# A change to a kernel

A Trainium2 kernel in raw Bass. Each change is traced through the code before it is run; then its result is given, and at the end why.

## The inputs

From the reference program:

~~~python
D_MODEL = 2048
BATCH = 1
SEQ = 512
DEPTH = 1
HEAD_DIM = 64
DIFF_HEADS = D_MODEL // 4 // (2 * HEAD_DIM)
FOX_HEADS = D_MODEL // 4 // HEAD_DIM
NSA_HEADS = D_MODEL // 2 // HEAD_DIM
NSA_GROUPS = 4
NSA_HPG = NSA_HEADS // NSA_GROUPS
CMP_BLOCK = 32
CMP_STRIDE = 16
CMP_HIDDEN = 256
SEL_BLOCK = 64
SEL_TOPK = 16
WINDOW = 512
QBLK = 128
NUM_BUCKETS = 32
MAX_DISTANCE = 128
N_GROUPS = 8
EXPERTS_PER_GROUP = 8
N_EXPERTS = N_GROUPS * EXPERTS_PER_GROUP
TOP_K_EXPERTS = 2
D_EXPERT = D_MODEL // 8
MOE_CHUNK = 128
RMS_EPS = 1e-6
NEG_INF = -1e30
SEL_FORCE = 1e4
D_IN = sum(SPLIT_SIZES)
D_MIX = DIFF_HEADS * 2 * HEAD_DIM + FOX_HEADS * HEAD_DIM + NSA_HEADS * HEAD_DIM
kernel_name = "hybrid_diff_fox_nsa_hmoe"
_drawn_inputs = setup_inputs
def setup_inputs(seed: int = 0) -> dict:
    key = jax.random.key(seed)
    ks = jax.random.split(key, 24)
    def nrm(k, shape, scale):
        return jax.random.normal(k, shape, jnp.float32) * scale
    return {
        "x": nrm(ks[0], (BATCH, SEQ, D_MODEL), 1.0),
        "ln1": 1.0 + nrm(ks[1], (DEPTH, D_MODEL), 0.02),
        "w_in": nrm(ks[2], (DEPTH, D_MODEL, D_IN), D_MODEL ** -0.5),
        "diff_lambda": nrm(ks[3], (DEPTH, 4, HEAD_DIM), 0.1),
        "diff_subln": 1.0 + nrm(ks[4], (DEPTH, 2 * HEAD_DIM), 0.02),
        "fox_bf": 1.0 + 3.0 * jax.random.uniform(ks[5], (DEPTH, FOX_HEADS), jnp.float32),
        "cmp_pos_k": nrm(ks[6], (DEPTH, CMP_BLOCK, HEAD_DIM), 0.1),
        "cmp_w1_k": nrm(ks[7], (DEPTH, CMP_BLOCK * HEAD_DIM, CMP_HIDDEN), (CMP_BLOCK * HEAD_DIM) ** -0.5),
        "cmp_w2_k": nrm(ks[8], (DEPTH, CMP_HIDDEN, HEAD_DIM), CMP_HIDDEN ** -0.5),
        "cmp_pos_v": nrm(ks[9], (DEPTH, CMP_BLOCK, HEAD_DIM), 0.1),
        "cmp_w1_v": nrm(ks[10], (DEPTH, CMP_BLOCK * HEAD_DIM, CMP_HIDDEN), (CMP_BLOCK * HEAD_DIM) ** -0.5),
        "cmp_w2_v": nrm(ks[11], (DEPTH, CMP_HIDDEN, HEAD_DIM), CMP_HIDDEN ** -0.5),
        "t5_table": nrm(ks[12], (NUM_BUCKETS, DIFF_HEADS + NSA_HEADS), 0.5),
        "w_out": nrm(ks[13], (DEPTH, D_MIX, D_MODEL), D_MIX ** -0.5),
        "ln2": 1.0 + nrm(ks[14], (DEPTH, D_MODEL), 0.02),
        "router_group_w": nrm(ks[15], (DEPTH, D_MODEL, N_GROUPS), D_MODEL ** -0.5),
        "router_group_b": nrm(ks[16], (DEPTH, N_GROUPS), 0.01),
        "router_expert_w": nrm(ks[17], (DEPTH, D_MODEL, N_EXPERTS), D_MODEL ** -0.5),
        "router_expert_b": nrm(ks[18], (DEPTH, N_EXPERTS), 0.01),
        "w_gate": nrm(ks[19], (DEPTH, N_EXPERTS, D_MODEL, D_EXPERT), D_MODEL ** -0.5),
        "w_up": nrm(ks[20], (DEPTH, N_EXPERTS, D_MODEL, D_EXPERT), D_MODEL ** -0.5),
        "w_down": nrm(ks[21], (DEPTH, N_EXPERTS, D_EXPERT, D_MODEL), D_EXPERT ** -0.5),
        "ln_f": 1.0 + nrm(ks[22], (D_MODEL,), 0.02),
    }
def setup_inputs(seed=0):
    import zlib
    import numpy as np
    out = dict(_drawn_inputs(seed))
    spreads = {}
    factors = {'diff_lambda': 8.0,
     'diff_subln': 13.616,
     'cmp_pos_k': 42.181,
     'router_group_b': 16.552,
     'router_expert_b': 27.818,
     'ln_f': 7.974,
     'cmp_w1_k': 2.998,
     'cmp_w2_k': 2.75,
     'cmp_pos_v': 4.65,
     'ln2': 5.193}
    for name, (base, spread) in spreads.items():
        noise = np.random.default_rng([zlib.crc32(name.encode()), seed]).standard_normal(out[name].shape)
        drawn = base * np.exp(spread * noise) if base else spread * noise
        out[name] = __import__('jax').numpy.asarray(drawn.astype(out[name].dtype))
    for name, factor in factors.items():
        out[name] = (out[name] * factor).astype(out[name].dtype)
    return out
~~~

## The kernel

This version passes the check below. Parts that the changes do not touch are left out, as marked.

~~~python
import math
from contextlib import ExitStack
import numpy as np
import concourse.bass as bass
from concourse import mybir
F32 = mybir.dt.float32
F32R = mybir.dt.float32r
BF16 = mybir.dt.bfloat16
I32 = mybir.dt.int32
U32 = mybir.dt.uint32
ALU = mybir.AluOpType
ACT = mybir.ActivationFunctionType
AX_X = mybir.AxisListType.X
P = 128
D = 2048
T = 512
NT = T // P
KT = D // P
HD = 64
# ... lines 20 to 33 left out
N_GROUPS = 8
PER_GROUP = 8
E_ALL = N_GROUPS * PER_GROUP
D_EXPERT = D // 8
EPS = 1e-6
# ... lines 39 to 65 left out
STEPS = {"diff": DIFF_STEPS, "fox": FOX_STEPS, "nsa": NSA_STEPS}
UNITS = 4
assert DIFF_HEADS == UNITS and FOX_HEADS == 2 * UNITS and GROUPS == UNITS
HEADS = [(kind, u) for kind in ("diff", "fox", "nsa") for u in range(UNITS)]
ALL = [(g, kind, HEADS[g][1], pr, qb) for g in range(len(HEADS)) for kind, pr, qb in STEPS[HEADS[g][0]]]
START = [[step[0] for step in ALL].index(g) for g in range(len(HEADS))] + [len(ALL)]
FOX0, NSA0 = START[UNITS], START[2 * UNITS]
LOOK = 3
# ... lines 74 to 110 left out
def fillings():
    out = [([], []) for _ in range(len(ALL))]
    for g in range(len(HEADS) - 1):
        lo, hi = max(START[g] - LOOK, 0), START[g + 1] - LOOK
        slots = [(n, half) for n in range(lo, hi) for half in range(2 if len(STEPS[HEADS[g][0]]) == NT else 1)]
# ... lines 116 to 123 left out
        slots = slots[:-1]
# ... lines 125 to 146 left out
def split_parts():
    places = [(n, half) for n in range(len(ALL)) for half in range(2)]
    begins, ends = {}, {}
    for z, (n, half) in enumerate(places):
        for tile, lo, hi, _ in FILL[n][half]:
# ... lines 152 to 156 left out
    for i in range(SPLIT_V, ALL_TILES):
        window = [z for z in range(ends[i - 2] + 1, begins[i]) if places[z][0] < NSA0 or places[z][1] == 1]
# ... lines 159 to 164 left out
CAP = 64
PASSES = T // CAP
PER = PER_GROUP
SLOTS = 6
CHUNKS = 3 * E_ALL
ONCE = (SLOTS, SLOTS + 1)
HALF = PER // 2 * CAP
BANK_ORDER = (0, 2, 1, 3)
assert 2 * CAP == P and CHUNKS % SLOTS == 0 and PER % 2 == 0
def slot_of(n):
    return None if n in ONCE else n if n < SLOTS else (n - len(ONCE)) % SLOTS
def loads_before(n):
    return sum(slot_of(i) == slot_of(n) for i in range(n))
# ... lines 178 to 228 left out
        if not all(isinstance(x, int) for x in counts):
# ... lines 230 to 237 left out
def hybrid_block_moe_kernel(nc, x_in, ln1, w_in, diff_lambda, diff_subln, fox_bf, cmp_pos_k, cmp_w1_k,
# ... lines 239 to 241 left out
    with ExitStack() as ctx:
# ... lines 243 to 251 left out
        KB = 256
        X0, HT0, MIX0, RING0, AT0, END = 0, 32 * KB, 64 * KB, 96 * KB, 128 * KB, 188 * KB
        arena, rounded = {}, {}
        for name, a, b in (("x", X0, HT0), ("ht", HT0, MIX0), ("mix", MIX0, RING0), ("ring", RING0, AT0), ("at", AT0, END)):
            place = -(-nc.sbuf_base // 32) * 32
            arena[a, b] = sb(f"{name}_region", [P, b - a])
            rounded[a, b] = nc.alloc_sbuf_tensor_at(f"{name}_rounded", [P, b - a], F32R, offset=place)
        def region(at, *shape, memory=arena):
            n = int(np.prod(shape))
            (a, whole), = [(a, t) for (a, b), t in memory.items() if a <= at and at + n <= b]
            flat = whole[:, at - a:at - a + n]
            if len(shape) == 1:
                return flat
            names = "abcd"[:len(shape)]
            return flat.rearrange(f"p ({' '.join(names)}) -> p {' '.join(names)}",
                                  **{k: v for k, v in zip(names[1:], shape[1:])})
# ... lines 268 to 294 left out
        chunk = [region(a, D_EXPERT * KT) for a in (AT0 + 12 * KB, AT0 + 28 * KB, AT0 + 44 * KB, X0, X0 + 16 * KB, RING0)]
# ... lines 296 to 303 stand in the diff
        y_sb = region(RING0 + 24 * KB, 2, T)
        pick = region(RING0 + 28 * KB, PER * CAP, memory=rounded)
# ... lines 306 to 358 left out
        ln2_sb = tiny(KT)
        ss4 = tiny(NT)
        fms = tiny(1)
# ... lines 362 to 366 left out
        row_rstd = tiny(N_GROUPS)
# ... lines 368 to 386 left out
        top1, top2 = tops[:, 0], tops[:, 1]
        marks = region(AT0 + 7 * KB + 3 * KB // 4, 2, NT, 2 * E_ALL)
        e_log = region(RING0 + 24 * KB, NT, E_ALL)
        cand = region(RING0 + 25 * KB, NT, E_ALL)
# ... lines 391 to 394 left out
        banks = psum("banks", [P, 8, T])
        S = banks[:, 0:4, :].rearrange("p (a b) t -> p a b t", a=2)
        PT = banks[:, 4:6, :]
        O = banks[:, 6, :].rearrange("p (a b c) -> p a b c", a=2, b=2)
        PJ = banks[:, 7, :]
        acc = banks[:, 0:4, :]
        first_banks = (banks[:, 6, :], PJ, banks[:, 2, :], banks[:, 3, :])
        later_banks = (banks[:, 6, :], PT[:, 0, :], PT[:, 1, :])
        whole_banks = (banks[:, 6, :], PJ, PT[:, 0, :], PT[:, 1, :])
        def ends_all(c, g, e8):
            return isinstance(c, int) and isinstance(g, int) and (g, e8) == (N_GROUPS - 1, PER - 1)
        def begins_all(c, g):
            return isinstance(c, int) and isinstance(g, int) and g == 0
        unit0 = {FIRST[0] + 1: S[:, 0, 0, :], FIRST[0] + 2: S[:, 1, 0, :]}
        lam_tmp = sb("lam_tmp", [P, 2, HD])
        g_tmp = sb("g_tmp", [P, 6, NT, N_GROUPS])
        r_tmp = sb("r_tmp", [P, 12, NT])
        revi = sb("revi", [P, E_ALL])
# ... lines 413 to 458 left out
        g_copied, xg_in, out_landed = sem("g_copied"), [sem(f"xg_in{b}") for b in range(2)], sem("out_landed")
        split_a, split_v, own_slots, pick_ready, picked = (sem("split_a"), sem("split_v"), sem("own_slots"),
                                                           sem("pick_ready"), sem("picked"))
        xT_a, xT_v = sem("xT_a"), sem("xT_v")
        ex_in = [sem(f"ex_in{s}") for s in range(SLOTS)]
        piece_in, tail_in = [sem(f"piece_in{k}") for k in range(4)], [sem(f"tail_in{m}") for m in range(2)]
        half_down, first_spread = sem("half_down"), sem("first_spread")
# ... lines 466 to 468 left out
        y_a, y_v, spread_built, spread_done = sem("y_a"), sem("y_v"), sem("spread_built"), sem("spread_done")
        acc_added, acc_squared, f_sum, f_ms, f_root, f_rec, f_out = (
            sem("acc_added"), sem("acc_squared"), sem("f_sum"), sem("f_ms"), sem("f_root"), sem("f_rec"), sem("f_out"))
# ... lines 472 to 495 left out
        def _(sp):
            for t in range(NT):
                sp.dma_start(x_first[:, t, :], x_rows[:, t, :]).then_inc(x_in_sem[t], 16)
                if t == 0:
                    sp.dma_start(ln1_row, row_to_all(ln1, 0, D)).then_inc(ln1_in, 16)
# ... lines 501 to 592 left out
            for n in range(2, SLOTS):
                load_chunk(n)
# ... lines 595 to 600 stand in the diff
            sp.wait_ge(logits_ready, 1)
            sp.dma_start(second_up, up_rows[:, 2, :]).then_inc(once_in[1], 16)
            for n in range(SLOTS + len(ONCE), CHUNKS - 3):
                chunk_used(n)
                load_chunk(n)
                if n == 15:
                    sp.wait_ge(gu_done, 3)
                    sp.dma_start(lnf_sb, row_to_all(ln_f, 0, D)).then_inc(lnf_in, 16)
# ... lines 609 to 643 left out
        def _(pool):
# ... lines 645 to 670 left out
            def gather(c, g, i, b):
                pool.wait_ge(idx_ready, c + 1)
                pool.wait_ge(out_landed, 16 * (c * N_GROUPS + g - 1) if not isinstance(g, int) or g > 0 else 16 * N_GROUPS * c)
                fence(c, g)
                nc.gpsimd.tensor_copy(g_idx[b][:], idx_i[:, bass.ds(g, 1)]).then_inc(g_copied, 1)
                pool.wait_ge(g_copied, c * N_GROUPS + g + 1)
                fence(c, g)
                pool.indirect_dma_start(
                    xg[b], None, x2_dram, bass.IndirectOffsetOnAxis(ap=g_idx[b][:].bitcast(U32), axis=0),
                    bounds_check=T - 1, oob_is_err=False).then_inc(xg_in[b], 16)
# ... lines 681 to 706 left out
        def _(pe):
            mm = nc.tensor.matmul
# ... lines 709 to 739 left out
            def turn(n, width=P):
# ... lines 741 to 793 left out
            def scores(n):
# ... lines 795 to 801 left out
                for half in range(2):
                    rows = slice(half * HD, (half + 1) * HD)
                    cols = slice(qb * P, (qb + 1) * P)
# ... lines 805 to 812 left out
                if kind == "both":
                    W = (qb + 1) * P
                    for win in range(2):
                        for half in range(2):
                            rows = slice(half * HD, (half + 1) * HD)
# ... lines 818 to 831 left out
            def values(n):
# ... lines 833 to 846 left out
                else:
# ... lines 848 to 850 left out
                    for j, (part, kb) in enumerate(blocks):
                        for half in range(2):
                            rows = slice(half * HD, (half + 1) * HD)
                            cols = {"fox": rows, "slc": slice(0, HD), "win": slice(HD, P)}[part]
# ... lines 855 to 987 left out
            for t in range(NT):
                for i in range(t + 1):
                    ins = mm(PT[:, 1, t * E_ALL:(t + 1) * E_ALL], before_b[:] if i == t else ones_b[:],
                             chosen[:, i, :], start=i == 0, stop=i == t)
            for i in range(NT):
                ins = mm(PT[:, 0, 0:E_ALL], ones_b[:], chosen[:, i, :], start=i == 0, stop=i == NT - 1)
# ... lines 994 to 997 left out
            def pick_half(h):
                pe.wait_ge(pick_ready, 1)
                pe.wait_ge(idx_ready, 1)
                if h:
                    pe.wait_ge(gu_done, 3)
                    pe.wait_ge(y_a, 3)
# ... lines 1004 to 1038 stand in the diff
                if isinstance(c, int):
                    n = 3 * (g * PER + e8) + kind
                    if n in ONCE:
                        pe.wait_ge(once_in[kind], 32 - 16 * kind)
                        parts = second_gate if kind == 0 else (second_up[:, 0:D], second_up[:, D:])
# ... lines 1044 to 1050 left out
            def spread_rows(c, g, e8):
                e = c * E_ALL + g * PER + e8
                pe.wait_ge(y_a, e + 1)
                if not ends_all(c, g, e8):
                    pe.wait_ge(y_v, e + 1)
                pe.wait_ge(spread_built, e + 1)
                if e8 == 0:
                    pe.wait_ge(acc_added, (c * N_GROUPS + g) * NT)
                fence(c, g)
                for m in range(2):
                    if m == 1 and ends_all(c, g, e8):
                        pe.wait_ge(y_v, e + 1)
                    for side in range(2):
                        rows = slice(side * CAP, (side + 1) * CAP)
                        ins = mm(acc[:, 2 * side + m, :], spread[e8 % 2][rows, :], y_sb[rows, m, :],
                                 start=e8 == 0, stop=e8 == PER - 1)
# ... lines 1067 to 1078 stand in the diff
                    pe.wait_ge(xT_a, 16)
                    pe.wait_ge(xT_v, 16)
# ... lines 1081 to 1086 stand in the diff
                    mm(PJ[0:CAP, 0:D_EXPERT], x, gate[j], start=j == 0, stop=j == KT - 1)
                    ins = mm(PJ[CAP:2 * CAP, 0:D_EXPERT], x, up[j], start=j == 0, stop=j == KT - 1)
                ins.then_inc(gu_done, 1)
                if marks_after:
# ... lines 1091 to 1096 stand in the diff
                fence(c, g)
                for j in range(2):
# ... lines 1099 to 1102 left out
                if e8 == PER // 2 - 1 and begins_all(c, g):
                    pe.wait_ge(xT_a, 16)
                    pe.wait_ge(xT_v, 16)
# ... lines 1106 to 1109 left out
                for m in range(2):
                    if ends_all(c, g, e8):
                        pe.wait_ge(tail_in[m], 16)
                    for j in range(2):
                        for side in range(2):
                            ins = mm(PT[side * CAP:(side + 1) * CAP, m, :], hidT[:, j, :],
                                     down[:, j, (2 * side + m) * T:(2 * side + m + 1) * T],
                                     start=j == 0, stop=j == 1)
# ... lines 1118 to 1133 stand in the diff
                with pe.Fori(1, PASSES + 1) as c:
# ... lines 1135 to 1145 stand in the diff
        def _(act):
            fn = nc.scalar.activation
# ... lines 1148 to 1151 left out
            def round_tile(n):
# ... lines 1153 to 1156 left out
                fn(w_high[n % 2][:, :, 0:width], ring[n % RING][:, :, 0:width], ACT.Copy).then_inc(w_rounded, 1)
# ... lines 1158 to 1160 left out
            def round_rows(t):
                for j in range(4):
                    g = 4 * t + j
                    act.wait_ge(hT_transposed, g + 1)
                    fn(hT_high[:, 4 * j:4 * j + 4, t * P:(t + 1) * P],
                       S[:, g // 2 % 2, g % 2, :].rearrange("p (a b) -> p a b", a=4), ACT.Copy).then_inc(hT_rounded, 1)
# ... lines 1167 to 1177 left out
            def take_out(n):
                g, name, _ = COLUMNS[n]
                if name == "misc":
                    act.wait_ge(projected, n + 1)
                    fn(turning[0:MISC, :], PJ[0:MISC, :], ACT.Copy).then_inc(staged_a, 1)
# ... lines 1183 to 1187 left out
                if name == "v":
                    fn(turning, PJ[:], ACT.Copy).then_inc(staged_a, 1)
# ... lines 1190 to 1198 left out
            def take_turned(n):
# ... lines 1200 to 1203 left out
                fn(v_live[g % 3].rearrange("p t n -> p (t n)"), PJ[:], ACT.Copy).then_inc(staged_a, 1)
# ... lines 1205 to 1209 left out
            fn(strip_sb[0:T5_HEADS, :], Oflat[0:T5_HEADS, 0:STRIP], ACT.Copy, scale=-1.0).then_inc(strip_copied, 1)
# ... lines 1211 to 1218 left out
            fn(fg[:].rearrange("p t n -> p (t n)"), PJ[:, 0:NT * MISC], ACT.Copy).then_inc(staged_a, 1)
            act.wait_ge(staged_a, 2)
            fn(gates, fg[:, :, FOX_HEADS:], ACT.Exp, scale=-1.0).then_inc(g_exp, 1)
# ... lines 1222 to 1225 left out
            fn(fz[:, 1], fz[:, 1], ACT.Exp, scale=-1.0).then_inc(f_exp, 1)
# ... lines 1227 to 1237 left out
            fn(negc_sb[0:FOX_HEADS, :], PT[0:FOX_HEADS, 1, :], ACT.Copy, scale=-1.0).then_inc(cum_copied_a, 1)
            act.wait_ge(gelu_in, 1)
            fn(gl_a, gl_a, ACT.Tanh, scale=math.sqrt(2 / math.pi)).then_inc(gelu_tanh, 1)
# ... lines 1241 to 1264 left out
            def copy_pT(n):
# ... lines 1266 to 1268 left out
                fn(cmp_pT if kind == "cmp" else pT[:, 0, 0:w], PT[:, 0, 0:w], ACT.Copy).then_inc(pT_copied_a, 1)
# ... lines 1270 to 1276 left out
            def out_copy(n):
                g, kind, u, pr, qb = ALL[n]
                cols = slice(qb * P, (qb + 1) * P)
# ... lines 1280 to 1289 left out
            def round_mix(c):
                act.wait_ge(out_done, OUTS[START[4 * c] if c < 3 else ALL_STEPS])
                fn(mixT_high_r[:, 4 * c:4 * c + 4, :], mixT[:, 4 * c:4 * c + 4, :], ACT.Copy).then_inc(mix_high, 1)
# ... lines 1293 to 1313 left out
            for u, bank in enumerate((PT[:, 0, :], PT[:, 1, :], PJ[:], Oflat)):
                act.wait_ge(diff_turned, u + 1)
                fn(mixT_high_r[:, u, :], bank, ACT.Copy).then_inc(diff_high, 1)
# ... lines 1317 to 1343 left out
            fn(g_tmp[:, 1], g_tmp[:, 0], ACT.Exp).then_inc(g_exped, 1)
# ... lines 1345 to 1353 stand in the diff
                    act.wait_ge(picked, (c * N_GROUPS + g) * KT + (KT + j + 1))
                    fn(xT[:, :, j, :], place[j % 4].rearrange("p (h s) -> p h s", h=2), ACT.Copy, scale=ln2_sb[:, j:j + 1])\
                        .then_inc(xT_a, 1)
            def copy_half(h):
                place = first_banks if h == 0 else later_banks
                for j in range(0, KT, 2):
                    act.wait_ge(picked, h * KT + j + 1)
                    fn(xT[:, h, j, :], place[j % len(place)][:, 0:HALF], ACT.Copy, scale=ln2_sb[:, j:j + 1]).then_inc(xT_a, 1)
            def square_rows(c, g, b):
                done = c * N_GROUPS + g
                for n, q in enumerate(BANK_ORDER):
                    act.wait_ge(acc_added, done * NT + (n + 1))
                    fn(squared2[:, q, :], xg[b][:, q * T:(q + 1) * T], ACT.Square, accum_out=ss4[:, q:q + 1]).then_inc(acc_squared, 1)
                act.wait_ge(f_ms, done + 1)
                fn(fms, fms, ACT.Sqrt).then_inc(f_root, 1)
            def expert(c, g, e8):
                e = c * E_ALL + g * PER + e8
                act.wait_ge(gu_done, e + 1)
                act.wait_ge(hid_done, e)
                fn(silu[0:CAP, :], PJ[0:CAP, 0:D_EXPERT], ACT.Silu).then_inc(silu_done, 1)
                if e8 == PER // 2 - 1 and begins_all(c, g):
                    copy_half(1)
                if ends_all(c, g, e8):
# ... lines 1377 to 1391 stand in the diff
            act.wait_ge(e_diff, 1)
# ... lines 1393 to 1399 stand in the diff
                with act.Fori(1, PASSES + 1) as c:
                    act.wait_ge(idx_ready, c + 1)
# ... lines 1402 to 1414 stand in the diff
        def _(dve):
# ... lines 1416 to 1420 left out
            def inverse_rms(t, count):
                v.tensor_scalar(ss[:, t:t + 1], ss[:, t:t + 1], 1.0 / D, EPS, ALU.mult, ALU.add).then_inc(ms_ready, 1)
                dve.wait_ge(root_ready, count)
                return v.reciprocal(rstd[:, t:t + 1], ss[:, t:t + 1])
            def low_rows(t):
                for j in range(4):
                    g = 4 * t + j
                    dve.wait_ge(hT_rounded, g + 1)
                    cols = (slice(None), slice(4 * j, 4 * j + 4), slice(t * P, (t + 1) * P))
                    v.tensor_tensor(hT_low[cols], S[:, g // 2 % 2, g % 2, :].rearrange("p (a b) -> p a b", a=4),
                                    hT_high[cols].bitcast(F32), ALU.subtract).then_inc(hT_copied, 1)
# ... lines 1432 to 1443 left out
            v.tensor_reduce(lam2, lam_tmp[:], AX_X, ALU.add).then_inc(lam_ready, 1)
# ... lines 1445 to 1462 left out
            v.scalar_tensor_tensor(fz[:, 2], fz[:, 0], 0.0, fz[:, 1], ALU.min, ALU.subtract).then_inc(logf_ready, 1)
# ... lines 1464 to 1510 left out
            def row_max(n):
# ... lines 1512 to 1521 left out
                if kind == "cmp":
# ... lines 1523 to 1525 left out
                    v.tensor_tensor(sc, sc, bcast(cmx, 3, CMP_PAD), ALU.subtract).then_inc(max_ready, 1)
                    return
                if kind == "fox":
# ... lines 1529 to 1536 left out
                    v.tensor_reduce(nmx[:, par, :], S[:, par, :, 0:W], AX_X, ALU.max, negate=True).then_inc(max_ready, 1)
# ... lines 1538 to 1619 left out
            def add_part(n):
# ... lines 1621 to 1626 left out
                xs = x_sb[:, t, m * T:(m + 1) * T]
                v.tensor_tensor(xs, xs, PJ[:], ALU.add).then_inc(part_added, 1)
# ... lines 1629 to 1631 left out
            for n in range(ALL_STEPS):
# ... lines 1633 to 1646 left out
                if n == NSA0 - 1:
                    v.tensor_scalar(dss, dss, 1.0 / (2 * HD), EPS, ALU.mult, ALU.add).then_inc(ms_ready, 1)
# ... lines 1649 to 1661 left out
            def add_out(m, t):
                dve.wait_ge(wo_ready, NT * m + t + 1)
                xs = x_sb[:, t, m * T:(m + 1) * T]
                v.tensor_tensor(xs, xs, S[:, t // 2, t % 2, :], ALU.add).then_inc(wo_added, 1)
            for m in range(NT):
                if m == NT - 2:
                    dve.wait_ge(rw_in, 32)
                    v.tensor_tensor(rw_sb, rw_sb, bcast(ln2_sb, 2, N_GROUPS + E_ALL), ALU.mult).then_inc(rw_ready, 1)
                for t in range(NT):
                    add_out(m, t)
            for t in range(NT):
                dve.wait_ge(row2_sum, NT * (NT - 1) + t + 1)
                link(v.tensor_reduce(ss[:, t:t + 1], ss2[:, t:t + 1, :], AX_X, ALU.add))
                v.tensor_scalar(ss[:, t:t + 1], ss[:, t:t + 1], 1.0 / D, EPS, ALU.mult, ALU.add).then_inc(ms_ready, 1)
# ... lines 1676 to 1678 left out
            R = N_GROUPS + E_ALL
            link(v.tensor_tensor(logits, PJ[:, 0:NT * R].rearrange("p (t r) -> p t r", t=NT), bcast(rstd, 2, R), ALU.mult))
# ... lines 1681 to 1694 stand in the diff
            v.tensor_tensor(placed[:, :, N_GROUPS:], g_hot, bcast(rstd, 2, N_GROUPS), ALU.mult)
            link(v.tensor_scalar(g_tmp[:, 4], g_hot, -2.0 * NEG, NEG, ALU.mult, ALU.add))
            link(v.tensor_tensor(e_log.rearrange("p t (g e) -> p t g e", g=N_GROUPS),
                                 e_all.rearrange("p t (g e) -> p t g e", g=N_GROUPS),
                                 bcast(g_tmp[:, 4], 3, PER_GROUP), ALU.min))
            dve.wait_ge(cums_ready, 1)
            link(v.tensor_tensor(g_tmp[:, 5], g_hot, acc[:, 3, 0:NT * N_GROUPS].rearrange("p (t g) -> p t g", t=NT), ALU.mult))
# ... lines 1702 to 1715 stand in the diff
            def split_low(c, g, i, b, q):
# ... lines 1717 to 1725 stand in the diff
                dve.wait_ge(own_slots, done + 1)
                v.tensor_tensor(pick.rearrange("p (e s) -> p e s", e=PER), bcast(iota, 1, PER), bcast(group_slots, 2, CAP),
# ... lines 1728 to 1731 left out
            link(v.tensor_scalar(slot_of_row, acc[:, 0, 0:E_ALL], -1.0, None, ALU.add))
            build_pick(0, 0)
            for q in range(4):
                split_low(0, 0, 0, 0, q)
            def copy_picked(c, g, first):
                place = first_banks if first else whole_banks
                for j in range(1, KT, 2):
                    dve.wait_ge(picked, (c * N_GROUPS + g) * KT + (KT + j + 1))
                    v.tensor_scalar(xT[:, :, j, :], place[j % 4].rearrange("p (h s) -> p h s", h=2), ln2_sb[:, j:j + 1], None,
                                    ALU.mult).then_inc(xT_v, 1)
            def copy_half(h):
                place = first_banks if h == 0 else later_banks
                for j in range(1, KT, 2):
                    dve.wait_ge(picked, h * KT + j + 1)
                    v.tensor_scalar(xT[:, h, j, :], place[j % len(place)][:, 0:HALF], ln2_sb[:, j:j + 1], None, ALU.mult)\
                        .then_inc(xT_v, 1)
            copy_half(0)
            link(v.tensor_tensor(cand2, tops, bcast(ranks, 1, 2), ALU.mult))
            link(v.tensor_reduce(rank_f[:], cand2, AX_X, ALU.add))
            v.tensor_tensor(slot_hot, bcast(bcast(iota, 1, NT), 1, 2), bcast(rank_f[:], 3, CAP), ALU.is_equal)
            dve.wait_ge(g_exped, 1)
            link(v.tensor_reduce(g_sum, g_tmp[:, 1], AX_X, ALU.add))
# ... lines 1754 to 1762 left out
            link(v.tensor_reduce(p_g[:, 0:1], PT[:, 0, 0:E_ALL], AX_X, ALU.max))
            link(v.scalar_tensor_tensor(p_g[:, 0:1], p_g[:, 1:2], -float(P - CAP), p_g[:, 0:1], ALU.add, ALU.max))
            v.tensor_copy(most_i[:], p_g[:, 0:1]).then_inc(most_ready, 1)
            def take_marks(c):
# ... lines 1767 to 1777 stand in the diff
                dve.wait_ge(silu_done, e + 1)
                dve.wait_ge(hid_transposed, e)
                v.tensor_tensor(hid[0:CAP, :], silu[0:CAP, :], PJ[CAP:2 * CAP, 0:D_EXPERT], ALU.mult).then_inc(hid_done, 1)
                if e8 == PER // 2 - 1 and begins_all(c, g):
                    copy_half(1)
# ... lines 1783 to 1802 stand in the diff
                v.reciprocal(frstd, fms).then_inc(f_rec, 1)
                if begins_all(c, g):
                    dve.wait_ge(lnf_in, 16)
                dve.wait_ge(f_rec, done + 1)
# ... lines 1807 to 1814 stand in the diff
                    if not final and e8 in (5, 6):
                        for q in range(2 * e8 - 10, 2 * e8 - 8):
# ... lines 1817 to 1824 stand in the diff
            dve.wait_ge(most_ready, 1)
            most = dve.value_load(most_i[0:1, 0:1], min_val=0, max_val=T)
# ... lines 1827 to 1874 left out
~~~

## The check

Each version is built for the chip and then run in the instruction-level simulator with its race detector on. The run must end, and the outputs must be finite and agree with the reference within bounds. A version can fail by a data race, a semaphore race, a deadlock, NaN or inf, wrong values, a read of memory that it has not written, or a refusal by the build. The simulator fills memory that was never written with NaN and refuses most reads of bytes that still belong to an earlier tile. The race detector takes semaphore waits and drains, with what follows from them, as order. Queue order serves between TensorE's matmuls and transposes, except in the row-tile case below; on another engine it does not order a compute instruction's write after an earlier compute instruction's read, whatever the distance. It also counts as data races, when nothing orders them, two engines on one PSUM bank and 32-partition quadrant, reads included; two matmuls from different row tiles of one tiling mode into one bank and quadrant; and two Pool instructions in which different Q7 cores both read or both write the same 16 partitions, the cores being counted from each operand's start partition. A wait on an engine's compute instruction covers its earlier compute instructions. Most reads of SBUF or PSUM bytes last written under another tensor's name are refused, padding included.

## Change 1, to the kernel above

~~~diff
--- before.py
+++ after.py
@@ -296,8 +296,8 @@
         xT = region(HT0, 2, KT, HALF)
         second_up = region(HT0 + 16 * KB, KT * D_EXPERT)
         xg = [region(MIX0 + 8 * KB * b, D) for b in range(2)]
-        hi = region(MIX0 + 16 * KB, KT, P, memory=rounded)
-        lo = region(MIX0 + 24 * KB, KT, P, memory=rounded)
+        hi = region(MIX0 + 16 * KB, D, memory=rounded)
+        lo = region(MIX0 + 24 * KB, D, memory=rounded)
         squared2 = region(MIX0 + 16 * KB, NT, T, memory=rounded)
         lnf_sb = region(RING0 + 16 * KB, D)
         second_gate = (xg[1], lnf_sb)
@@ -595,6 +595,7 @@
             sp.wait_ge(x2_stored, 16 * NT)
             sp.wait_ge(x2_transposed, 4 * NT)
             sp.wait_ge(row2_sum, NT * NT)
+            sp.wait_ge(xg_in[0], 16)
             for k in range(2):
                 half = slice(k * KT // 2 * D_EXPERT, (k + 1) * KT // 2 * D_EXPERT)
                 sp.dma_start(second_gate[k], gate_rows[:, 2, half]).then_inc(once_in[0], 16)
@@ -1004,35 +1005,31 @@
                     pe.wait_ge(y_v, 3)
                 place = first_banks if h == 0 else later_banks
                 n = len(place)
+                pe.wait_ge(split_a, 4)
+                pe.wait_ge(split_v, 4)
                 for j in range(KT):
-                    if h == 0 and j % 4 == 0:
-                        pe.wait_ge(split_a, j // 4 + 1)
-                        pe.wait_ge(split_v, j // 4 + 1)
                     if j >= n:
                         pe.wait_ge(xT_v if (j - n) % 2 else xT_a, h * 8 + (j - n) // 2 + 1)
                     slots = pick[:, h * HALF:(h + 1) * HALF]
-                    mm(place[j % n][:, 0:HALF], hi[:, j, :], slots, start=True, stop=False)
-                    mm(place[j % n][:, 0:HALF], lo[:, j, :], slots, start=False, stop=True).then_inc(picked, 1)
-            def pick_rows(c, g, spread_at):
+                    mm(place[j % n][:, 0:HALF], hi[:, j:D:KT], slots, start=True, stop=False)
+                    mm(place[j % n][:, 0:HALF], lo[:, j:D:KT], slots, start=False, stop=True).then_inc(picked, 1)
+            def pick_rows(c, g, first):
                 done = c * N_GROUPS + g
-                place = first_banks if spread_at is None else whole_banks
+                place = first_banks if first else whole_banks
                 pe.wait_ge(pick_ready, done + 1)
-                if spread_at is None:
+                if first:
                     pe.wait_ge(idx_ready, c + 1)
+                pe.wait_ge(split_a, done * 4 + 4)
+                pe.wait_ge(split_v, done * 4 + 4)
                 for j in range(KT):
-                    if j % 4 == 0:
-                        pe.wait_ge(split_a, done * 4 + (j // 4 + 1))
-                        pe.wait_ge(split_v, done * 4 + (j // 4 + 1))
-                    if j == 2 and spread_at is not None:
+                    if j == 2 and not first:
                         pe.wait_ge(y_a, c * E_ALL + g * PER)
                         pe.wait_ge(y_v, c * E_ALL + g * PER)
                     if j >= 4:
                         pe.wait_ge(xT_v if j % 2 else xT_a, done * 8 + 8 + (j - 2) // 2)
                     fence(c, g)
-                    mm(place[j % 4], hi[:, j, :], pick, start=True, stop=False)
-                    mm(place[j % 4], lo[:, j, :], pick, start=False, stop=True).then_inc(picked, 1)
-                    if j == 3 and spread_at is not None:
-                        spread_rows(c, spread_at, PER - 1)
+                    mm(place[j % 4], hi[:, j:D:KT], pick, start=True, stop=False)
+                    mm(place[j % 4], lo[:, j:D:KT], pick, start=False, stop=True).then_inc(picked, 1)
             def chunk_landed(c, g, e8, kind):
                 slot = (3 * e8 + kind) % SLOTS
                 before = (c - 1) * (CHUNKS // SLOTS) + g * (3 * PER // SLOTS) + (SLOT_LOADS[slot] + (3 * e8 + kind) // SLOTS)
@@ -1067,12 +1064,12 @@
                     if m == 0 and e8 == PER - 1:
                         ins.then_inc(first_spread, 1)
                 ins.then_inc(spread_done, 1)
-            def expert(c, g, e8, marks_after):
+            def expert(c, g, e8, begins, marks_after):
                 e = c * E_ALL + g * PER + e8
                 gate = chunk_landed(c, g, e8, 0)
                 up = chunk_landed(c, g, e8, 1)
-                if e8 == 0:
-                    late = 0 if begins_all(c, g) else 8
+                late = 0 if begins_all(c, g) else 8
+                if e8 == 0 and not isinstance(c, int):
                     pe.wait_ge(xT_a, (c * N_GROUPS + g) * 8 + (8 + late))
                     pe.wait_ge(xT_v, (c * N_GROUPS + g) * 8 + (8 + late))
                 if e8 == PER // 2 and begins_all(c, g):
@@ -1081,6 +1078,8 @@
                 pe.wait_ge(hid_done, e)
                 fence(c, g)
                 for j in range(KT):
+                    if e8 == 0 and isinstance(c, int):
+                        pe.wait_ge(xT_v if j % 2 else xT_a, g * 8 + late + j // 2 + 1)
                     if j % 4 == 0 and ends_all(c, g, e8):
                         pe.wait_ge(piece_in[j // 4], 32)
                     x = xT[:, e8 // 4, j, e8 % 4 * CAP:(e8 % 4 + 1) * CAP]
@@ -1091,6 +1090,8 @@
                     place_marks(c)
                 if e8 > 0:
                     spread_rows(c, g, e8 - 1)
+                elif not begins:
+                    spread_rows(c, g - 1, PER - 1)
                 if e8 == PER // 2 - 1 and begins_all(c, g):
                     pick_half(1)
                 pe.wait_ge(hid_done, e + 1)
@@ -1118,16 +1119,16 @@
                     if m == 0:
                         ins.then_inc(half_down, 1)
                 ins.then_inc(down_done, 1)
-            def group(c, g, final):
+            def group(c, g, begins, final):
                 for e8 in range(PER):
-                    expert(c, g, e8, isinstance(c, int) and isinstance(g, int) and g == 0 and e8 == 0)
+                    expert(c, g, e8, begins, begins_all(c, g) and e8 == 0)
                 if final:
                     spread_rows(c, g, PER - 1)
                 else:
-                    pick_rows(c, g + 1, g)
+                    pick_rows(c, g + 1, False)
             pick_half(0)
             for g in range(N_GROUPS):
-                group(0, g, g == N_GROUPS - 1)
+                group(0, g, g == 0, g == N_GROUPS - 1)
             pe.wait_ge(most_ready, 1)
             most = pe.value_load(most_i[0:1, 0:1], min_val=0, max_val=T)
             with pe.If(most > CAP):
@@ -1135,11 +1136,11 @@
                     place_rows(c)
                     place_slots(c)
                     place_marks(c)
-                    pick_rows(c, 0, None)
-                    group(c, 0, False)
+                    pick_rows(c, 0, True)
+                    group(c, 0, True, False)
                     with pe.Fori(1, N_GROUPS - 1) as g:
-                        group(c, g, False)
-                    group(c, N_GROUPS - 1, True)
+                        group(c, g, False, False)
+                    group(c, N_GROUPS - 1, False, True)
             with pe.Else():
                 pe.wait_ge(most_ready, 1)
         @block.scalar
@@ -1345,9 +1346,8 @@
             def split_high(c, g, i, b, q):
                 if q == 0:
                     act.wait_ge(xg_in[b], (c * (N_GROUPS // 2) + i) * 16 + 16)
-                rows = xg[b].rearrange("r (p k) -> r k p", k=KT)
-                fn(hi[:, 4 * q:4 * q + 4, :], rows[:, 4 * q:4 * q + 4, :], ACT.Copy,
-                   scale=row_rstd[:, bass.ds(g, 1)]).then_inc(split_a, 1)
+                cols = slice(q * T, (q + 1) * T)
+                fn(hi[:, cols], xg[b][:, cols], ACT.Copy, scale=row_rstd[:, bass.ds(g, 1)]).then_inc(split_a, 1)
             def copy_picked(c, g, first):
                 place = first_banks if first else whole_banks
                 for j in range(0, KT, 2):
@@ -1377,15 +1377,18 @@
                     fn(warm, ident[:, 0:1], ACT.Sqrt)
                 act.wait_ge(half_down, e + 1)
                 fn(y_sb[:, 0, :], PT[:, 0, :], ACT.Copy).then_inc(y_a, 1)
-            def group(c, g, i, b, final):
+            def group(c, g, i, b, begins, final):
                 for e8 in range(PER):
                     expert(c, g, e8)
+                    if e8 == 0 and not begins:
+                        square_rows(c, g - 1, 1 - b)
                     if not final and e8 in (5, 6):
                         for q in range(2 * e8 - 10, 2 * e8 - 8):
                             split_high(c, g + 1, i + b, 1 - b, q)
                 if not final:
                     copy_picked(c, g + 1, False)
-                square_rows(c, g, b)
+                if final:
+                    square_rows(c, g, b)
             act.wait_ge(idx_ready, 1)
             for q in range(4):
                 split_high(0, 0, 0, 0, q)
@@ -1393,7 +1396,7 @@
             fn(r_tmp[:, 4], r_tmp[:, 3], ACT.Exp).then_inc(e_exped, 1)
             copy_half(0)
             for g in range(N_GROUPS):
-                group(0, g, g // 2, g % 2, g == N_GROUPS - 1)
+                group(0, g, g // 2, g % 2, g == 0, g == N_GROUPS - 1)
             act.wait_ge(most_ready, 1)
             most = act.value_load(most_i[0:1, 0:1], min_val=0, max_val=T)
             with act.If(most > CAP):
@@ -1402,13 +1405,13 @@
                     for q in range(4):
                         split_high(c, 0, 0, 0, q)
                     copy_picked(c, 0, True)
-                    group(c, 0, 0, 0, False)
-                    group(c, 1, 0, 1, False)
+                    group(c, 0, 0, 0, True, False)
+                    group(c, 1, 0, 1, False, False)
                     with act.Fori(1, N_GROUPS // 2 - 1) as i:
                         for b in range(2):
-                            group(c, i * 2 + b, i, b, False)
-                    group(c, N_GROUPS - 2, N_GROUPS // 2 - 1, 0, False)
-                    group(c, N_GROUPS - 1, N_GROUPS // 2 - 1, 1, True)
+                            group(c, i * 2 + b, i, b, False, False)
+                    group(c, N_GROUPS - 2, N_GROUPS // 2 - 1, 0, False, False)
+                    group(c, N_GROUPS - 1, N_GROUPS // 2 - 1, 1, False, True)
             with act.Else():
                 act.wait_ge(most_ready, 1)
         @block.vector
@@ -1681,14 +1684,16 @@
             link(v.tensor_tensor(logits, logits, bcast(rb_sb, 1, NT), ALU.add))
             g_log, e_all = logits[:, :, 0:N_GROUPS], logits[:, :, N_GROUPS:]
             g_m, g_sum, g_c, d12, ex, v1, v2, one_e, p_g, c1 = [r_tmp[:, j] for j in (0, 1, 2, 3, 4, 5, 6, 7, 8, 9)]
-            def first_max(onehot, vals, best, cands, order, tmp, n):
+            def is_best(vals, best, cands, n):
                 link(v.tensor_reduce(best, vals, AX_X, ALU.max))
                 link(v.tensor_tensor(cands, vals, bcast(best, 2, n), ALU.is_equal))
+            def first_of(onehot, cands, order, tmp, n):
                 link(v.tensor_tensor(cands, cands, bcast(order, 1, NT), ALU.mult))
                 link(v.tensor_reduce(tmp, cands, AX_X, ALU.max))
                 link(v.tensor_tensor(onehot, cands, bcast(tmp, 2, n), ALU.is_equal))
             g_hot = g_tmp[:, 3]
-            first_max(g_hot, g_log, g_m, g_tmp[:, 2], revi[:, 0:N_GROUPS], g_c, N_GROUPS)
+            is_best(g_log, g_m, g_tmp[:, 2], N_GROUPS)
+            first_of(g_hot, g_tmp[:, 2], revi[:, 0:N_GROUPS], g_c, N_GROUPS)
             v.tensor_copy(group_hot[:], g_hot).then_inc(group_ready, 1)
             v.tensor_tensor(g_tmp[:, 0], g_log, bcast(g_m, 2, N_GROUPS), ALU.subtract).then_inc(g_max, 1)
             v.tensor_tensor(placed[:, :, 0:N_GROUPS], g_hot, bcast(tok_m[:], 2, N_GROUPS), ALU.mult)
@@ -1702,14 +1707,16 @@
             link(v.tensor_reduce(grank, g_tmp[:, 5], AX_X, ALU.add))
             v.tensor_tensor(row_hot, bcast(row_iota, 1, NT), bcast(grank, 2, P), ALU.is_equal).then_inc(row_hot_ready, 1)
             link(v.tensor_reduce(p_g[:, 1:2], acc[:, 3, NT * N_GROUPS:(NT + 1) * N_GROUPS], AX_X, ALU.max))
-            first_max(top1, e_log, v1, cand, revi[:], c1, E_ALL)
+            is_best(e_log, v1, cand, E_ALL)
             def take_rows(c):
                 dve.wait_ge(rows_ready2, c + 1)
                 v.tensor_copy(row_rstd, acc[:, 2, N_GROUPS:2 * N_GROUPS])
                 v.tensor_scalar(idx_i[:], acc[:, 2, 0:N_GROUPS], float(OUT_OF_RANGE), None, ALU.add).then_inc(idx_ready, 1)
             take_rows(0)
+            first_of(top1, cand, revi[:], c1, E_ALL)
             link(v.scalar_tensor_tensor(e_log, top1, NEG, e_log, ALU.mult, ALU.add))
-            first_max(top2, e_log, v2, cand, revi[:], c1, E_ALL)
+            is_best(e_log, v2, cand, E_ALL)
+            first_of(top2, cand, revi[:], c1, E_ALL)
             v.tensor_tensor(chosen[:], top1, top2, ALU.add).then_inc(chosen_ready, 1)
             v.tensor_tensor(d12, v2, v1, ALU.subtract).then_inc(e_diff, 1)
             ranks = PT[:, 1, 0:NT * E_ALL].rearrange("p (t e) -> p t e", t=NT)
@@ -1717,9 +1724,9 @@
                 if q == 0:
                     dve.wait_ge(xg_in[b], (c * (N_GROUPS // 2) + i) * 16 + 16)
                 dve.wait_ge(split_a, (c * N_GROUPS + g) * 4 + (q + 1))
-                rows = xg[b].rearrange("r (p k) -> r k p", k=KT)
-                v.scalar_tensor_tensor(lo[:, 4 * q:4 * q + 4, :], rows[:, 4 * q:4 * q + 4, :], row_rstd[:, bass.ds(g, 1)],
-                                       hi[:, 4 * q:4 * q + 4, :].bitcast(F32), ALU.mult, ALU.subtract).then_inc(split_v, 1)
+                cols = slice(q * T, (q + 1) * T)
+                v.scalar_tensor_tensor(lo[:, cols], xg[b][:, cols], row_rstd[:, bass.ds(g, 1)], hi[:, cols].bitcast(F32),
+                                       ALU.mult, ALU.subtract).then_inc(split_v, 1)
             def build_pick(c, g):
                 done = c * N_GROUPS + g
                 v.tensor_copy(group_slots, slot_of_row[:, bass.ds(g * PER, PER)]).then_inc(own_slots, 1)
@@ -1767,11 +1774,25 @@
                 dve.wait_ge(spread_ready, c + 1)
                 link(v.tensor_scalar(row_of_slot, acc[:, 1, 0:E_ALL], -1.0, None, ALU.add))
                 link(v.tensor_copy(weight_of_slot, acc[:, 1, E_ALL:2 * E_ALL]))
+            def add_rows(c, g, b):
+                done = c * N_GROUPS + g
+                dve.wait_ge(first_spread, done + 1)
+                for q in BANK_ORDER:
+                    if q == BANK_ORDER[2]:
+                        dve.wait_ge(spread_done, done * PER + PER)
+                    xs = xg[b][:, q * T:(q + 1) * T]
+                    v.tensor_tensor(xs, xs, acc[:, q, :], ALU.add).then_inc(acc_added, 1)
+            def sum_rows(c, g):
+                done = c * N_GROUPS + g
+                dve.wait_ge(acc_squared, done * NT + NT)
+                v.tensor_reduce(fms, ss4, AX_X, ALU.add).then_inc(f_sum, 1)
+                dve.wait_ge(f_sum, done + 1)
+                v.tensor_scalar(fms, fms, 1.0 / D, EPS, ALU.mult, ALU.add).then_inc(f_ms, 1)
             def build_spread(c, g, e8):
                 at = bass.ds(g * PER + e8, 1)
                 v.tensor_scalar(spread[e8 % 2], row_iota, row_of_slot[:, at], weight_of_slot[:, at],
                                 ALU.is_equal, ALU.mult).then_inc(spread_built, 1)
-            def expert(c, g, e8, marks_after):
+            def expert(c, g, e8, b, begins, marks_after):
                 e = c * E_ALL + g * PER + e8
                 if marks_after:
                     take_marks(c)
@@ -1783,20 +1804,12 @@
                 dve.wait_ge(hid_transposed, e + 1)
                 v.tensor_copy(hidT, PJ[:, D_EXPERT:D_EXPERT + 2 * CAP].rearrange("p (a b) -> p a b", a=2)).then_inc(hidT_done, 1)
                 build_spread(c, g, e8)
+                if e8 == 0 and not begins:
+                    add_rows(c, g - 1, 1 - b)
                 dve.wait_ge(down_done, e + 1)
                 v.tensor_copy(y_sb[:, 1, :], PT[:, 1, :]).then_inc(y_v, 1)
-            def add_acc(c, g, b):
-                done = c * N_GROUPS + g
-                dve.wait_ge(first_spread, done + 1)
-                for q in BANK_ORDER:
-                    if q == BANK_ORDER[2]:
-                        dve.wait_ge(spread_done, done * PER + PER)
-                    xs = xg[b][:, q * T:(q + 1) * T]
-                    v.tensor_tensor(xs, xs, acc[:, q, :], ALU.add).then_inc(acc_added, 1)
-                dve.wait_ge(acc_squared, done * NT + NT)
-                v.tensor_reduce(fms, ss4, AX_X, ALU.add).then_inc(f_sum, 1)
-                dve.wait_ge(f_sum, done + 1)
-                v.tensor_scalar(fms, fms, 1.0 / D, EPS, ALU.mult, ALU.add).then_inc(f_ms, 1)
+                if e8 == 0 and not begins:
+                    sum_rows(c, g - 1)
             def last_norm(c, g, b):
                 done = c * N_GROUPS + g
                 dve.wait_ge(f_root, done + 1)
@@ -1807,8 +1820,8 @@
                 v.scalar_tensor_tensor(xg[b], xg[b], frstd, lnf_sb, ALU.mult, ALU.mult).then_inc(f_out, 1)
             def group(c, g, i, b, final, begins):
                 for e8 in range(PER):
-                    expert(c, g, e8, begins and isinstance(c, int) and e8 == 0)
-                    if e8 == 0 and not begins:
+                    expert(c, g, e8, b, begins, begins_all(c, g) and e8 == 0)
+                    if e8 == 1 and not begins:
                         last_norm(c, g - 1, 1 - b)
                     if not final and e8 == 4:
                         build_pick(c, g + 1)
@@ -1817,8 +1830,9 @@
                             split_low(c, g + 1, i + b, 1 - b, q)
                 if not final:
                     copy_picked(c, g + 1, False)
-                add_acc(c, g, b)
-                if final:
+                else:
+                    add_rows(c, g, b)
+                    sum_rows(c, g)
                     last_norm(c, g, b)
             for g in range(N_GROUPS):
                 group(0, g, g // 2, g % 2, g == N_GROUPS - 1, g == 0)
~~~

### Trace

1. The diff, hunk by hunk.
 - `hi`, `lo`: shape (KT, P) becomes flat D, same bytes (MIX0+16 KB and +24 KB, 8 KB each); `squared2` still overlays `hi`.
 - Sync queue: an added `xg_in[0]` ≥ 16 before the `second_gate` loads.
 - `pick_half`, `pick_rows`: strided slices `j:D:KT`; `split_a`/`split_v` waited in full before the loop; the embedded `spread_rows` call goes.
 - PE `expert`: the whole-`xT` wait at `e8 == 0` stays only for symbolic `c`; for integer `c` it becomes one wait per `j` inside the gate/up loop; `spread_rows(g-1, 7)` now follows the gate/up of expert 0.
 - `group` and its callers on PE: a `begins` argument.
 - ACT: `split_high` works on contiguous column blocks; `square_rows` of group g-1 moves behind expert 0 of group g.
 - DVE: `first_max` split into `is_best` and `first_of`, `take_rows(0)` moved ahead of `first_of`; `split_low` contiguous; `add_acc` split into `add_rows` and `sum_rows`, moved into expert 0 of the next group; `last_norm` moved to `e8 == 1`.

2. Do the strided slices pick the same columns? The old view `"r (p k) -> r k p"` put column p·16+j at `hi[:, j, p]`. The new `hi` keeps source order, and `j:D:KT` gives j, 16+j, …, 2032+j: 128 columns, the same set in the same order. It is a stationary operand in SBUF with an element step along dim 1, and partitions still come from dim 0. Values are equal.
 Each slice now spans all four column blocks, so all four splits must be finished: `split_a`, `split_v` ≥ 4 (done·4+4 later). Both are waited for before the loop, which closes this.

3. Sync wait. `second_gate[0]` is `xg[1]`; the awaited gather is `gather(0, 0, 0, 0)` into `xg[0]`, which needs `idx_ready` 1 from `take_rows(0)`. None of the printed producers of that needs `second_gate`, whose consumer is expert 0's third chunk set. No cycle appears.

4. Routing. `is_best` leaves the equality mask in `cand`; `first_of` multiplies that mask in place, as before. `take_rows(0)` in between writes `row_rstd` and `idx_i`, and touches neither `cand` nor `v1`. For the second choice, `is_best` follows the linked update of `e_log`. The arithmetic is the same.

5. `spread_rows(g-1, 7)` after gate/up of (g, 0): its `y_a`, `y_v` and `spread_built` counts come from expert 7 of g-1, already issued on ACT and DVE ahead of group g. It reads `spread[1]`; `build_spread(g, 0)` writes `spread[0]`. The next writer of `spread[1]`, in expert 1, first waits for `hid_transposed` of that expert, which PE issues after this spread. `y_sb`: its next writers wait for `half_down`/`down_done` of (g, 0), later on PE than the spread. Closed by these waits.

6. Deadlock among the moved parts? PE of (g, 0): gate/up, spread 7 (`first_spread`, `spread_done`), hidden transposes, down. DVE: `hid`, `hidT`, `build_spread`, then `add_rows(g-1)`, whose two waits are met by the spread already issued; then `y_v`. ACT: silu, `y_sb[:, 0]`, then `square_rows(g-1)`, which needs `acc_added`. DVE `sum_rows` needs `acc_squared`; ACT then needs `f_ms`. PE's `spread_rows(g, 0)`, in expert 1, needs `acc_added` = g·4, supplied by `add_rows(g-1)`. For g = 1 that is 4. No cycle.

7. `squared2` over `hi`: does `square_rows(g-1)` overwrite `hi` while `pick_rows(g)` still reads it? ACT has passed `gu_done` of (g, 0), issued on PE behind the last pick, so the readers are over. The following `split_high`, at `e8` 5, comes after `f_ms`, which follows from `acc_squared`. Ordered.

8. Now the removed wait in PE `expert`. Earlier, at `e8 == 0`, PE waited for all 8 `xT_a` and all 8 `xT_v` of the group (in group 0, of its first half) before any gate/up matmul. Now only
 `pe.wait_ge(xT_v if j % 2 else xT_a, g * 8 + late + j // 2 + 1)`
 stands per `j`. That covers the read of `xT[:, …, j, …]`. Did the removed wait protect something else too?
 The output of gate/up is `PJ[0:CAP, 0:D_EXPERT]` and `PJ[CAP:2 * CAP, 0:D_EXPERT]`: bank 7, all four quadrants. PJ is also a pick bank, `first_banks[1]` and `whole_banks[1]`, used for j = 1, 5, 9, 13. The odd j are drained by DVE in `copy_half`/`copy_picked`.

9. Group 0 by hand, `pick_half(0)`, n = 4. Pick 13 writes PJ after `xT_v` ≥ (13−4)//2+1 = 5, the copy of j = 9. Pick 14 waits for `xT_a` ≥ 6 (copy of 10). Pick 15 waits for `xT_v` ≥ 6, the copy of j = 11. Nothing in `pick_half` waits for the 7th `xT_v`, the copy of j = 13 out of PJ.
 Then `expert(0, 0, 0)`: `chunk_landed` twice (weights); the `e8 == PER // 2` waits do not apply; `hid_done` ≥ 0 is trivial. At j = 0, `late` = 0, so `xT_a` ≥ 1, met long before. The matmul with `start=True` goes into PJ[0:64, 0:256], and the second into PJ[64:128, 0:256].
 `xT_v` ≥ 7 is asked for only at j = 13 of this loop. So the writes for j = 0 to 12 into bank 7 have no wait behind DVE's
 `v.tensor_scalar(xT[:, h, j, :], place[j % len(place)][:, 0:HALF], …)` with j = 13, which reads PJ columns 0:256, the same columns.

10. Could another wait close it? At j = 1 PE asks for `xT_v` ≥ 1, at j = 11 for 6: all below 7. The `xT_a` increments come from ACT copies, which wait on `picked` and do not follow DVE's copy 13. Part of `chunk_landed` is left out; the printed lines wait there for weight arrival, a DMA semaphore, and for group 0 those are first loads without a link to DVE's copies. PE queue order holds pick 13 before gate/up, but not DVE's read between them.

11. Later groups, g = 1. `pick_rows` at j = 15 waits for `xT_v` ≥ 8+8+6 = 22, the copy of 11; copy 13 would be 23. Gate/up at j = 0 waits for `xT_a` ≥ 8+8+1 = 17. The same hole, and so for g = 7. For symbolic `c` the full wait remains and the hole is absent.

12. Effect. The Trainium skill's PSUM page says two engines on one bank and quadrant at once collide, and that the hardware does not arbitrate. Here the very bytes are also overwritten: the read of pick 13 may return gate sums, so `xT[…, 13, …]` may be wrong as well.

13. Remaining places. `last_norm` at `e8 == 1` waits for `f_root`, which ACT supplies after expert 0; its output feeds the store, and `gather` for the next group waits on `out_landed` before `split_high` at `e8` 5. Buffer parity `1 - b` matches group g-1. No fault found there.

14. Weighing: one fault, present in the first group on every run, because no printed wait orders gate/up's first write to bank 7 after DVE's copy of pick 13. Wrong values could follow, but the race detector should meet the unordered pair first. The forecast is a data race on PSUM bank 7.

Verdict before the run: it fails with a data race (chance of passing: 4 in 100).

### Result

The version failed with a data race.

~~~text
PsumBankConflict: PSUM bank conflict (core 0): PE WRITE(banks) and the earlier DVE READ(banks) both use PSUM bank 7, partitions 0-31, and nothing orders them: the earlier instruction is DVE instruction #1139 and engine PE is only synchronized with DVE instructions through #1138.
Prior Instruction I-17052 : DVE TensorScalarPtr wait:S[picked]>=14 out=[dt.float32@ht_region_set+3328:[[8192, 128], [1, 256]]] in=[dt.float32@banks_set+3584:[[4096, 128], [1, 256]], dt.float32@small_set+598:[[896, 128], [1, 1]]] op0=AluOpType.mult reverse0=False op1=AluOpType.bypass reverse1=False apply_transpose=False is_tensor_scalar_addr=False is_scalar_tensor_tensor=False is_tensor_tensor_scan=False negate_second_output=False  update:S[xT_v]++1
Current Instruction I-6569 :  PE Matmult wait:S[xT_a]>=1 out=[dt.float32@banks_set+3584:[[4096, 64], [1, 256]]] in=[dt.float32@at_region_set+3072:[[15360, 128], [1, 256]], dt.float32@ht_region_set:[[8192, 128], [1, 64]]] start_tensor_calc=True stop_tensor_calc=False tile_size=(128, 64) tile_position=(0, 0) 
~~~

## Trying a fix

Steps 8 to 11 found it. DVE #1139, after `picked` ≥ 14, is the copy of j = 13 out of bank 7; the PE `Matmult` behind `xT_a` ≥ 1 is gate/up at j = 0, synchronized only through #1138. A repair can supply `xT_v` at the group's seventh count before that write.

~~~diff
--- before.py
+++ after.py
@@ -1070,4 +1070,6 @@
                 up = chunk_landed(c, g, e8, 1)
                 late = 0 if begins_all(c, g) else 8
+                if e8 == 0 and isinstance(c, int):
+                    pe.wait_ge(xT_v, g * 8 + late + 7)
                 if e8 == 0 and not isinstance(c, int):
                     pe.wait_ge(xT_a, (c * N_GROUPS + g) * 8 + (8 + late))
~~~

The count is 7 for group 0, 23 for group 1 and 71 for group 7, each the DVE copy of j = 13, the last pick in `PJ`. ACT copies never read that bank. All picks that this count covers are issued before the wait, so no cycle arises. The per-`j` waits still reach every copy before `PT` and `acc` are written. What remains is a second fault hidden by this one, perhaps in the moved `add_rows` or `square_rows`; their printed waits close. Chance of passing: 88 in 100.

The patched version passed the check.

The pass confirms that `xT_v` at `g * 8 + late + 7` orders gate/up behind DVE's last copy out of `PJ`, and that the check finds no second fault behind it; the patched version was not run on a chip. It cures the fault. Given up is only the overlap of gate/up for j = 0 to 12 with DVE's copy of j = 13, which is the conflict itself: the copies up to j = 11 had already been awaited by pick 15, and gate/up may still overlap DVE's copy of j = 15 and the last ACT copies. The loop's own `xT_v` waits up to j = 13 are now redundant; the rest of change 1 stays.

## Why change 1 failed

The deciding rule is the check's: two engines on one PSUM bank and 32-partition quadrant need an order between them, reads included. Before the change, PE waited for all eight copies of ACT and all eight of DVE, which guarded `PJ` along with `xT`. The Trainium skill's PSUM page says the hardware does not arbitrate such a collision, so a run on a chip would be faulty when the two overlap.

The trace in hindsight. Steps 8 to 11 decided it, and their numbers hold when recounted.

One side remark is false. Step 3 calls the consumer of `second_gate` "expert 0's third chunk set"; with `n = 3 * (g * PER + e8) + kind` and `ONCE` = (6, 7), it is expert 2's gate chunk, n = 6. The verdict does not depend on it.

Step 10 rested on left-out lines of `chunk_landed`; the message settles that doubt, since no wait in them had synchronized PE with DVE's copy of j = 13.

To carry over. When a wait for a whole set of copies is split into per-item waits, check what else it protected: here, the PSUM bank that the copies read and the next matmul overwrites, besides the data they write.
